# A change to a kernel

A Trainium2 kernel in Tile. Each change is traced through the code before it is run; then its result is given, and at the end why.

## The inputs

From the reference program:

~~~python
D_MODEL = 2048
BATCH = 1
SEQ = 256
DEPTH = 2
GRID_W = 64
HEAD_DIM = 128
ROPE_THETA = 500000.0
ROPE_DIM = HEAD_DIM // 4
NORM_EPS = 1e-6
NA_HEADS = 8
NA_KH_MAX = 8
NA_KW = 16
SW_Q_HEADS = 8
SW_KV_HEADS = 2
SW_WINDOW = 128
SW_BLOCK = 128
DIFF_HEADS = 8
Q_BLOCK = 128
MEM_LEN = 256
MEM_HEADS = 4
D_FF = 4 * D_MODEL
NA_W = NA_HEADS * HEAD_DIM
SW_QW = SW_Q_HEADS * HEAD_DIM
SW_KVW = SW_KV_HEADS * HEAD_DIM
EVEN_IN = 3 * NA_W + SW_QW + 2 * SW_KVW
EVEN_OUT = NA_W + SW_QW
DIFF_W = DIFF_HEADS * 2 * HEAD_DIM
ODD_IN = 3 * DIFF_W
MEM_W = MEM_HEADS * HEAD_DIM
N_EVEN = (DEPTH + 1) // 2
N_ODD = DEPTH // 2
kernel_name = "hybrid_natten_swa_diffattn_encoder"
_drawn_inputs = setup_inputs
def setup_inputs(seed: int = 0) -> dict:
    key = jax.random.key(seed)
    ks = jax.random.split(key, 32)
    f32 = jnp.float32
    def w(k, shape, fan_in):
        return jax.random.normal(k, shape, f32) * fan_in ** -0.5
    def gain(k, shape):
        return 1.0 + 0.05 * jax.random.normal(k, shape, f32)
    return {
        "x": jax.random.normal(ks[0], (BATCH, SEQ, D_MODEL), f32),
        "mem": jax.random.normal(ks[1], (BATCH, MEM_LEN, D_MODEL), f32),
        "even_w_in": w(ks[2], (N_EVEN, D_MODEL, EVEN_IN), D_MODEL),
        "even_w_out": w(ks[3], (N_EVEN, EVEN_OUT, D_MODEL), EVEN_OUT),
        "na_rpb": 0.5 * jax.random.normal(ks[4], (N_EVEN, NA_HEADS, 2 * NA_KH_MAX - 1, 2 * NA_KW - 1), f32),
        "sw_sinks": jax.random.normal(ks[5], (N_EVEN, SW_Q_HEADS), f32),
        "odd_w_in": w(ks[6], (N_ODD, D_MODEL, ODD_IN), D_MODEL),
        "odd_w_out": w(ks[7], (N_ODD, DIFF_W, D_MODEL), DIFF_W),
        "diff_lam_q1": 0.1 * jax.random.normal(ks[8], (N_ODD, HEAD_DIM), f32),
        "diff_lam_k1": 0.1 * jax.random.normal(ks[9], (N_ODD, HEAD_DIM), f32),
        "diff_lam_q2": 0.1 * jax.random.normal(ks[10], (N_ODD, HEAD_DIM), f32),
        "diff_lam_k2": 0.1 * jax.random.normal(ks[11], (N_ODD, HEAD_DIM), f32),
        "diff_subln_g": gain(ks[12], (N_ODD, 2 * HEAD_DIM)),
        "mix_pre_g": gain(ks[13], (DEPTH, D_MODEL)),
        "mix_post_g": gain(ks[14], (DEPTH, D_MODEL)),
        "mem_norm_g": gain(ks[15], (DEPTH, D_MODEL)),
        "mem_pre_g": gain(ks[16], (DEPTH, D_MODEL)),
        "mem_post_g": gain(ks[17], (DEPTH, D_MODEL)),
        "mem_wq": w(ks[18], (DEPTH, D_MODEL, MEM_W), D_MODEL),
        "mem_wk": w(ks[19], (DEPTH, D_MODEL, MEM_W), D_MODEL),
        "mem_wv": w(ks[20], (DEPTH, D_MODEL, MEM_W), D_MODEL),
        "mem_wo": w(ks[21], (DEPTH, MEM_W, D_MODEL), MEM_W),
        "mlp_pre_g": gain(ks[22], (DEPTH, D_MODEL)),
        "mlp_post_g": gain(ks[23], (DEPTH, D_MODEL)),
        "mlp_w_up": w(ks[24], (DEPTH, D_MODEL, D_FF), D_MODEL),
        "mlp_w_down": w(ks[25], (DEPTH, D_FF, D_MODEL), D_FF),
    }
def setup_inputs(seed=0):
    import zlib
    import numpy as np
    out = dict(_drawn_inputs(seed))
    spreads = {}
    factors = {'sw_sinks': 8.0,
     'diff_lam_q1': 4.38,
     'diff_lam_k1': 5.743,
     'diff_lam_q2': 4.481,
     'diff_lam_k2': 3.695,
     'diff_subln_g': 2.699}
    for name, (base, spread) in spreads.items():
        noise = np.random.default_rng([zlib.crc32(name.encode()), seed]).standard_normal(out[name].shape)
        drawn = base * np.exp(spread * noise) if base else spread * noise
        out[name] = __import__('jax').numpy.asarray(drawn.astype(out[name].dtype))
    for name, factor in factors.items():
        out[name] = (out[name] * factor).astype(out[name].dtype)
    return out
~~~

## The kernel

This version passes the check below.

~~~python
import heapq
import math
from contextlib import ExitStack
import numpy as np
import concourse.bass as bass
import concourse.tile as tile
from concourse import mybir
from concourse._compat import with_exitstack
F32 = mybir.dt.float32
F32R = mybir.dt.float32r
BF16 = mybir.dt.bfloat16
AF = mybir.ActivationFunctionType
ALU = mybir.AluOpType
AX = mybir.AxisListType
P = 128
D = 2048
S = 256
KT = D // P
NT = S // P
NEPS = 1e-6
DH = 128
SCALE = DH ** -0.5
NEG = -1.0e30
GRID_W = 64
NA_KW = 16
NW = 9
NPB = 2
X_SHIFT = 24
NG = 16
D_TR, D_EV, D_ROPE = 8, 3, 8
SW_GAP, SW_T, SW_M = 4, 8, 7
NA_GAP, NA_T, NA_M = 5, 14, 9
ME_GAP, ME_T, ME_M = 5, 9, 12
D_TRS, D_RMS, D_EVM, D_EVU, M_TR, M_GO = 4, 13, 11, 6, 11, 1
A_ROPE, A_NA, M_AT = 10, 1, 8
A_DF, DF_GAP, DF_T, DF_M, DF_O = 6, 5, 7, 4, 8
AHEAD = 4
L_MQ, L_MV, L_UP, L_Q = 6, 5, 8, 6
START = (2, 6, "AAAaABaBabbraBBabababbbab")
G_MIX, G_MEM, G_MLP, G_MN = 0, 2, 4, 6
LAM_INIT = 0.8 - 0.6 * math.exp(-0.3 * 1)
C_COS, C_SIN, C_SWM, C_NAM, C_ID, C_N = 0, 64, 128, 512, 576, 704
def shape_constants():
    inv = np.float32(1.0) / (
        np.float32(500000.0) ** (np.arange(0, 32, 2, dtype=np.float32) / np.float32(32))
    )
    ang = np.arange(S, dtype=np.float32)[:, None] * inv[None, :].astype(np.float32)
    cos, sin = np.cos(ang), np.sin(ang)
    c = np.zeros((P, C_N), np.float32)
    for t in range(NT):
        r = slice(t * P, (t + 1) * P)
        c[:, C_COS + t * 32 : C_COS + t * 32 + 32] = np.concatenate([cos[r], cos[r]], 1)
        c[:, C_SIN + t * 32 : C_SIN + t * 32 + 32] = np.concatenate([-sin[r], sin[r]], 1)
        q = np.arange(t * P, (t + 1) * P)[:, None]
        k = np.arange(S)[None, :]
        c[:, C_SWM + P * (1 - t) : C_SWM + P * (1 - t) + S] = np.where(np.abs(q - k) <= 128, 0.0, NEG)
    j = (np.arange(P) % GRID_W)[:, None]
    st = np.clip(j - NA_KW // 2, 0, GRID_W - NA_KW)
    col = np.arange(GRID_W)[None, :]
    c[:, C_NAM : C_NAM + GRID_W] = np.where((col >= st) & (col < st + NA_KW), 0.0, NEG)
    c[:, C_ID : C_ID + P] = np.eye(P, dtype=np.float32)
    return c
@with_exitstack
def trunk(
    ctx: ExitStack, tc, consts, x, mem, even_w_in, even_w_out, na_rpb, sw_sinks, odd_w_in, odd_w_out,
    diff_lam_q1, diff_lam_k1, diff_lam_q2, diff_lam_k2, diff_subln_g, mix_pre_g, mix_post_g,
    mem_norm_g, mem_pre_g, mem_post_g, mem_wq, mem_wk, mem_wv, mem_wo, mlp_pre_g, mlp_post_g,
    mlp_w_up, mlp_w_down, out,
):
    nc = tc.nc
    V, A, G, PE = nc.vector, nc.scalar, nc.gpsimd, nc.tensor
    keep = ctx.enter_context(tc.tile_pool(name="keep", bufs=1))
    shift = ctx.enter_context(tc.tile_pool(name="shift", bufs=1))
    shift.tile([P, X_SHIFT], F32, name="shift")
    wp = ctx.enter_context(tc.tile_pool(name="wp", bufs=NW))
    rawp = ctx.enter_context(tc.tile_pool(name="rawp", bufs=3))
    gp = ctx.enter_context(tc.tile_pool(name="gp", bufs=1))
    sb = ctx.enter_context(tc.tile_pool(name="sb", bufs=1))
    sm = ctx.enter_context(tc.tile_pool(name="sm", bufs=3))
    dr = ctx.enter_context(tc.tile_pool(name="dr", bufs=1, space=bass.MemoryType.DRAM))
    ps = ctx.enter_context(tc.tile_pool(name="ps", bufs=1, space=bass.MemoryType.PSUM))
    h = keep.tile([P, NT, D], F32, name="h")
    y = keep.tile([P, NT, D], F32, name="y")
    xT = keep.tile([P, KT, 2, NT, P], F32R, name="xT")
    cst = keep.tile([P, C_N], F32, name="cst")
    mhalf = keep.tile([P, 1], F32, name="mhalf")
    sink = keep.tile([P, 8], F32, name="sink")
    gains = keep.tile([P, P], F32, name="gains")
    rsm = keep.tile([P, NT], F32, name="rsm")
    nlam = keep.tile([P, 1], F32, name="nlam")
    ident = cst[:, C_ID : C_ID + P]
    def mm_ps():
        return ps.tile([P, 512], F32, tag="mm", bufs=3, name="mm")
    def tr_ps():
        return ps.tile([P, 512], F32, tag="tr", bufs=2, name="tr")
    def at_ps():
        return ps.tile([P, 512], F32, tag="at", bufs=3, name="at")
    def bcast_row(row, n):
        return bass.AP(tensor=row.tensor, offset=row.offset, ap=[[0, P], [1, n]])
    def gain(row):
        g = gp.tile([P, D], F32, tag="g", name="g")
        nc.sync.dma_start(g, bcast_row(row, D))
        return g
    pe = ctx.enter_context(tc.manual_schedule(engines={mybir.EngineType.PE}))
    class Line:
        def __init__(self):
            self.now, self.q, self.n = 0, [], 0
        def later(self, ticks, fn):
            self.n += 1
            heapq.heappush(self.q, (self.now + ticks, self.n, fn))
        def when(self, ticks, ready, fn):
            def go():
                if ready():
                    fn()
                else:
                    self.later(1, go)
            self.later(ticks, go)
        def tick(self):
            self.now += 1
            while self.q and self.q[0][0] <= self.now:
                heapq.heappop(self.q)[2]()
        def until(self, done):
            while not done():
                self.now, _, fn = heapq.heappop(self.q)
                fn()
    line = Line()
    class Weights:
        def __init__(self):
            self.specs, self.tiles, self.n, self.wait, self.open = [], {}, 0, [], set()
            self.goal, self.live = -1, 0
        def plan_in(self, src, n0, g, spare=(), gate=None):
            a = len(self.specs)
            for kp in range(8):
                tag = spare[kp] if kp < len(spare) else None
                self.specs.append((src, 2 * kp, n0, tag, gate if tag is not None else None, g))
            return a
        def plan_out(self, src, k0):
            a = len(self.specs)
            for n in range(4):
                for kp in range(2):
                    self.specs.append((src, k0 + 2 * kp, n * 512, None, None, None))
            return a
        def load(self, j):
            src, k0, n0, tag, _, g = self.specs[j]
            raw = rawp.tile([P, 2, 512], F32, tag="raw", name="raw")
            nc.sync.dma_start(
                raw, src[k0 * P : (k0 + 2) * P, n0 : n0 + 512].rearrange("(k p) n -> p k n", p=P)
            )
            if tag is None:
                w = wp.tile([P, 2, 2, 512], F32R, tag="w", name="w")
            else:
                w = sb.tile([P, 2, 2, 512], F32R, tag=tag, bufs=1, name="w")
            if g is None:
                A.copy(w[:, 0], raw)
                V.tensor_tensor(w[:, 1], raw, w[:, 0].bitcast(F32), ALU.subtract)
            else:
                for kk in range(2):
                    gk = gains[:, g * KT + k0 + kk : g * KT + k0 + kk + 1]
                    A.activation(w[:, 0, kk], raw[:, kk], AF.Copy, scale=gk)
                    V.scalar_tensor_tensor(
                        w[:, 1, kk], raw[:, kk], gk, w[:, 0, kk].bitcast(F32), ALU.mult, ALU.subtract
                    )
            self.tiles[j] = w
        def pump(self):
            while self.n < min(self.goal + 1, len(self.specs)):
                _, _, _, tag, g, _ = self.specs[self.n]
                if g is None or g in self.open:
                    if tag is None:
                        if self.live == NW:
                            return
                        self.live += 1
                    self.load(self.n)
                else:
                    self.wait.append(self.n)
                self.n += 1
        def upto(self, j):
            self.goal = max(self.goal, j)
            self.pump()
        def free(self, gate):
            self.open.add(gate)
            for j in self.wait:
                self.load(j)
            self.wait = []
        def get(self, j):
            self.upto(j + AHEAD)
            return self.tiles[j]
        def done(self, j):
            if self.specs[j][3] is not None:
                return
            self.live -= 1
            self.pump()
    W = Weights()
    class Issued:
        def __init__(self):
            self.at, self.keep, self.x, self.h = set(), [], {}, [0, 0]
        def wrote(self, tile_, t):
            self.at.add((id(tile_), t))
            self.keep.append(tile_)
        def has(self, *tiles):
            return all((id(a), t) in self.at for a in tiles for t in range(NT))
        def has_x(self, t, n, of_mem):
            return self.x[t, n] == ("mem" if of_mem else self.h[t])
    I = Issued()
    PAIRS = ((0, 0), (0, 1), (1, 0))
    def mm3(pt, lhs, rhs, first, last):
        for i, (a, b) in enumerate(PAIRS):
            PE.matmul(pt, lhs(a), rhs(b), start=first and i == 0, stop=last and i == 2)
    def xT_lhs(kt, t):
        return lambda a: xT[:, kt, a, t, :]
    def in_step(pt, u, kp, t):
        w = W.get(u + kp)
        line.until(lambda: I.has_x(t, kp // 2, W.specs[u + kp][5] >= G_MN))
        for kk in range(2):
            kt = 2 * kp + kk
            mm3(pt, xT_lhs(kt, t), lambda b: w[:, b, kk, :], kt == 0, kt == KT - 1)
            if kk == 1 and t == NT - 1:
                W.done(u + kp)
            line.tick()
    def in_block(u, evac, lag=0, between=None):
        pts = {}
        for i in range(8 + lag):
            for t, kp in enumerate((i, i - lag)):
                if not 0 <= kp < 8:
                    continue
                if kp == 0:
                    pts[t] = mm_ps()
                in_step(pts[t], u, kp, t)
                if kp == 7 and lag:
                    evac(t, pts[t])
                    if between is not None:
                        between(t)
        if not lag:
            for t in range(NT):
                evac(t, pts[t])
    def out_block(u, lt, first, done=None, stagger=False):
        def chunk(t, n):
            pt = mm_ps()
            for kt in range(4):
                w = W.get(u + 2 * n + kt // 2)
                mm3(
                    pt, lambda a: lt[:, a, kt, t * P : (t + 1) * P], lambda b: w[:, b, kt % 2, :],
                    kt == 0, kt == 3,
                )
                if kt % 2 == 1 and t == NT - 1:
                    W.done(u + 2 * n + kt // 2)
                line.tick()
            ysl = y[:, t, n * 512 : (n + 1) * 512]
            if done is not None:
                if first:
                    done(t, n, pt)
                else:
                    V.tensor_tensor(ysl, pt, ysl, ALU.add)
                    done(t, n, ysl)
            elif first:
                A.copy(ysl, pt)
            else:
                V.tensor_tensor(ysl, pt, ysl, ALU.add)
        order = [(t, n) for t in range(NT) for n in range(4)]
        for t, n in order if stagger else sorted(order, key=lambda x: x[1]):
            chunk(t, n)
    def sumsq(dst, src):
        j = sb.tile([P, 512], BF16, tag="junk", bufs=1, name="junk")
        A.activation(j[:, : src.shape[-1]], src, AF.Square, accum_out=dst)
    def inv_sqrt(b):
        r = sm.tile([P, 1], F32, tag="rr", name="rr", bufs=10)
        G.tensor_tensor(r, b, mhalf, ALU.pow)
        return r
    def rstd(ss, n, width):
        b = sm.tile([P, 1], F32, tag="rb", name="rb")
        if n > 1:
            V.tensor_reduce(b, ss[:, 0:n], AX.X, ALU.add)
        else:
            b = ss
        V.tensor_scalar(b, b, 1.0 / width, NEPS, ALU.mult, ALU.add)
        return inv_sqrt(b)
    def split_x(t, n, src):
        a, b = (xT[:, 4 * n : 4 * n + 4, i, t, :] for i in range(2))
        A.copy(a, src)
        V.tensor_tensor(b, src, a.bitcast(F32), ALU.subtract)
    def transposed(t, n):
        pt = tr_ps()
        for i in range(4):
            k = 4 * n + i
            PE.transpose(pt[:, i * P : (i + 1) * P], h[:, t, k * P : (k + 1) * P], ident)
        split_x(t, n, pt.rearrange("p (k c) -> p k c", c=P))
        I.x[t, n] = I.h[t]
    def rms_of_h(t):
        ss = sm.tile([P, 4], F32, tag="ss", name="ss")
        for n in range(4):
            sumsq(ss[:, n : n + 1], h[:, t, n * 512 : (n + 1) * 512])
        return rstd(ss, 4, D)
    class Leave:
        def __init__(self, post, pre, eps=None):
            self.post, self.pre, self.eps = post, pre, eps
            self.ss = [sm.tile([P, 4], F32, tag="ssl", name="ssl") for _ in range(NT)]
            self.part = [sm.tile([P, 1], F32, tag="part", name="part") for _ in range(NT)]
            self.next = [None] * NT
        def __call__(self, t, n, c):
            ss, part = self.ss[t], self.part[t]
            sumsq(ss[:, n : n + 1], c)
            ys = [y[:, t, m * 512 : (m + 1) * 512] for m in range(4)]
            if n == 3 and c.space != bass.MemoryType.PSUM:
                ys[3] = sb.tile([P, 512], F32, tag="p", bufs=NPB, name="y3")
            V.tensor_tensor(ys[n], c, self.post[:, n * 512 : (n + 1) * 512], ALU.mult)
            if n == 2:
                V.tensor_reduce(part, ss[:, 0:3], AX.X, ALU.add)
                e = NEPS if self.eps is None else self.eps[t]
                V.tensor_scalar(part, part, 1.0 / D, e, ALU.mult, ALU.add)
            if n < 3:
                return
            b = sm.tile([P, 1], F32, tag="rb", name="rb")
            V.tensor_scalar(b, ss[:, 3:4], 1.0 / D, part, ALU.mult, ALU.add)
            r = inv_sqrt(b)
            I.h[t] += 1
            for m in range(4):
                sl = slice(m * 512, (m + 1) * 512)
                V.scalar_tensor_tensor(h[:, t, sl], ys[m], r, h[:, t, sl], ALU.mult, ALU.add)
                if self.pre is None:
                    nc.sync.dma_start(out[0, t * P : (t + 1) * P, sl], h[:, t, sl])
                else:
                    line.later(D_TR + D_TRS * m, lambda m=m: transposed(t, m))
            if self.pre is not None:
                line.later(D_TR + D_RMS, lambda: self.next.__setitem__(t, rms_of_h(t)))
    def split_to(hi, lo, src):
        A.copy(hi, src)
        V.tensor_tensor(lo, src, hi.bitcast(F32), ALU.subtract)
    def scaled_split(dst, t, w, src, r):
        A.activation(dst[:, 0, t, :w], src, AF.Copy, scale=r)
        V.scalar_tensor_tensor(
            dst[:, 1, t, :w], src, r, dst[:, 0, t, :w].bitcast(F32), ALU.mult, ALU.subtract
        )
    def rope(tile_, t, nh):
        v = tile_.rearrange("p (h d) -> p h d", d=DH)
        cos = cst[:, C_COS + t * 32 : C_COS + t * 32 + 32].unsqueeze(1).broadcast_to([P, nh, 32])
        sin = cst[:, C_SIN + t * 32 : C_SIN + t * 32 + 32].unsqueeze(1).broadcast_to([P, nh, 32])
        u = sb.tile([P, 4, 32], F32, tag="rope", bufs=1, name="rope")
        V.tensor_tensor(u[:, :nh, 0:16], v[:, :nh, 16:32], sin[:, :, 0:16], ALU.mult)
        V.tensor_tensor(u[:, :nh, 16:32], v[:, :nh, 0:16], sin[:, :, 16:32], ALU.mult)
        V.tensor_tensor(v[:, :nh, 0:32], v[:, :nh, 0:32], cos, ALU.mult)
        V.tensor_tensor(v[:, :nh, 0:32], v[:, :nh, 0:32], u[:, :nh], ALU.add)
    def evac_T(dst, r, q=False, roped=0, width=512, ev=None):
        def f(t, pt):
            rt = r[t]
            assert rt is not None
            if q:
                rt = sm.tile([P, 1], F32, tag="rs", name="rs", bufs=4)
                V.tensor_scalar_mul(rt, r[t], SCALE)
            u = sb.tile([P, 512], F32, tag="q", bufs=2, name="q")
            A.activation(u[:, :width], pt[:, :width], AF.Copy, scale=rt)
            if roped:
                rope(u[:, :width], t, roped)
            def turn():
                tp = tr_ps()
                n = width // P
                for i in range(n):
                    PE.transpose(tp[:, i * P : (i + 1) * P], u[:, i * P : (i + 1) * P], ident)
                d = [dst[:, a, t, 0:n, :].rearrange("p k c -> p (k c)") for a in range(2)]
                split_to(d[0], d[1], tp[:, :width])
                I.wrote(dst, t)
            line.later(D_ROPE + t if roped else (D_EV if ev is None else ev) + t, turn)
        return f
    def evac_V(dst, r):
        def f(t, pt):
            assert r[t] is not None
            scaled_split(dst, t, 512, pt, r[t])
            I.wrote(dst, t)
        return f
    def qT_tile():
        return sb.tile([P, 2, NT, 4, P], F32R, tag="qT", bufs=1, name="qT")
    def kT_tile():
        return sb.tile([P, 2, NT, 4, P], F32R, tag="kT", bufs=1, name="kT")
    def v_tile():
        return sb.tile([P, 2, NT, 512], F32R, tag="v", bufs=1, name="v")
    def lt_tile(tag="lt"):
        return sb.tile([P, 2, 4, S], F32R, tag=tag, bufs=1, name="lt")
    def scores(qT, qh, kT, kh):
        sc = at_ps()
        for t in range(NT):
            mm3(sc[:, t * S : (t + 1) * S], lambda a: qT[:, a, t, qh, :], lambda b: kT[:, b, :, kh, :], True, True)
        return sc
    def softmax(sc, bias=None, snk=None):
        p = sb.tile([P, NT, S], F32, tag="p", bufs=NPB, name="p")
        m = sm.tile([P, NT], F32, tag="m", name="m")
        scv = sc.rearrange("p (t k) -> p t k", t=NT)
        if bias is not None:
            for t in range(NT):
                init = snk if snk is not None else 3.0 * NEG
                V.tensor_tensor_reduce(
                    p[:, t], scv[:, t], bias(t), 1.0, init, ALU.add, ALU.max, m[:, t : t + 1]
                )
        else:
            V.tensor_reduce(m, scv, AX.X, ALU.max)
        nm = sm.tile([P, NT], F32, tag="nm", name="nm")
        V.tensor_scalar_mul(nm, m, -1.0)
        s = sm.tile([P, NT], F32, tag="s", name="s")
        for t in range(NT):
            A.activation(
                p[:, t], (p if bias is not None else scv)[:, t], AF.Exp, bias=nm[:, t : t + 1],
                accum_out=s[:, t : t + 1],
            )
        if snk is not None:
            e = sm.tile([P, NT], F32, tag="e", name="e")
            A.activation(e, nm, AF.Exp, bias=snk)
            V.tensor_tensor(s, s, e, ALU.add)
        r = sm.tile([P, NT], F32, tag="r", name="r")
        V.reciprocal(r, s)
        return p, r
    def p_T(p, tag="pT"):
        pT = sb.tile([P, 2, NT, S], F32R, tag=tag, bufs=2 if tag == "pT" else 1, name="pT")
        tp = at_ps()
        for t in range(NT):
            for kt in range(NT):
                PE.transpose(tp[:, kt * S + t * P : kt * S + (t + 1) * P], p[:, t, kt * P : (kt + 1) * P], ident)
        d = [pT[:, a].rearrange("p k q -> p (k q)") for a in range(2)]
        split_to(d[0], d[1], tp)
        return pT
    class Heads:
        def __init__(self, qT, kT, kh, v, vh, bias=None, snk=None, tags=("pT",) * 4, lag=(5, 7, 3)):
            self.lag = lag
            self.a = (qT, kT, kh, v, vh, bias, snk, tags)
            self.lt, self.n, self.pT = None, 0, [None] * 4
        def probs(self, i):
            qT, kT, kh, v, vh, bias, snk, tags = self.a
            b = bias(i) if bias is not None else None
            sc = scores(qT, i, kT, kh(i))
            p, r = softmax(sc, b, snk(i) if snk is not None else None)
            for t in range(NT):
                V.tensor_scalar_mul(p[:, t], p[:, t], r[:, t : t + 1])
            def turn():
                self.pT[i] = p_T(p, tags[i])
            line.later(self.lag[1], turn)
        def mix(self, i):
            v, vh = self.a[3], self.a[4]
            if self.lt is None:
                self.lt = lt_tile()
            o = at_ps()
            for kt in range(NT):
                mm3(
                    o[:, :S], lambda a: v[:, a, kt, vh(i) * DH : (vh(i) + 1) * DH],
                    lambda b: self.pT[i][:, b, kt, :], kt == 0, kt == NT - 1,
                )
            split_to(self.lt[:, 0, i, :], self.lt[:, 1, i, :], o[:, :S])
            self.n += 1
        def start(self, at, mix=True):
            qT, kT, v = self.a[0], self.a[1], self.a[3]
            for i in range(4):
                line.when(at + self.lag[0] * i, lambda: I.has(qT, kT), lambda i=i: self.probs(i))
                if mix:
                    line.when(
                        at + sum(self.lag[1:]) + self.lag[0] * i,
                        lambda i=i: self.pT[i] is not None and I.has(v), lambda i=i: self.mix(i),
                    )
            return self
        def finish(self):
            line.until(lambda: self.n == 4)
            return self.lt
    V.memset(mhalf, -0.5)
    w_in, w_out, o_in, o_out = even_w_in[0], even_w_out[0], odd_w_in[0], odd_w_out[0]
    U = {"kv": W.plan_in(w_in, 4096, G_MIX)}
    nc.sync.dma_start(ident, consts[:, C_ID : C_ID + P])
    graw = sb.tile([P, P], F32, tag="q", bufs=2, name="graw")
    for i, a in enumerate((mix_pre_g, mem_pre_g, mlp_pre_g, mem_norm_g)):
        nc.sync.dma_start(graw[32 * i : 32 * i + 32, :], a.rearrange("l (k p) -> (l k) p", p=P))
    def load_x(t, eng, ns):
        for n in ns:
            sl = slice(n * 512, (n + 1) * 512)
            eng.dma_start(h[:, t, sl], x[0, t * P : (t + 1) * P, sl])
    load_x(0, nc.scalar, (0, 1))
    gp_ = at_ps()
    PE.transpose(gp_[:, :P], graw, ident)
    V.tensor_copy(gains, gp_[:, :P])
    U["qs0"] = W.plan_in(w_in, 3072, G_MIX)
    U["qs1"] = W.plan_in(w_in, 3584, G_MIX)
    U["os0"] = W.plan_out(w_out, 8)
    U["qa0"] = W.plan_in(w_in, 0, G_MIX)
    U["os1"] = W.plan_out(w_out, 12)
    U["ka0"] = W.plan_in(w_in, 1024, G_MIX)
    U["va0"] = W.plan_in(w_in, 2048, G_MIX)
    U["qa1"] = W.plan_in(w_in, 512, G_MIX)
    U["oa0"] = W.plan_out(w_out, 0)
    U["ka1"] = W.plan_in(w_in, 1536, G_MIX)
    U["va1"] = W.plan_in(w_in, 2560, G_MIX)
    def plan_rest(l, o):
        U["mk", l] = W.plan_in(mem_wk[l], 0, G_MN + l)
        U[o] = W.plan_out(w_out if l == 0 else o_out, 4 if l == 0 else 12)
        U["mq", l] = W.plan_in(mem_wq[l], 0, G_MEM + l, ("v",), ("mq", l))
        U["mv", l] = W.plan_in(mem_wv[l], 0, G_MN + l)
        U["mo", l] = W.plan_out(mem_wo[l], 0)
        U["up", l, 0] = W.plan_in(mlp_w_up[l], 0, G_MLP + l, ("qT", "kT", "v"), ("up", l))
        for g in range(NG):
            if g + 1 < NG:
                U["up", l, g + 1] = W.plan_in(mlp_w_up[l], 512 * (g + 1), G_MLP + l)
            U["dn", l, g] = W.plan_out(mlp_w_down[l], 4 * g)
    plan_rest(0, "oa1")
    U["q", 0] = W.plan_in(o_in, 0, G_MIX + 1, ("lt", "kT", "v"), "odd")
    for b in range(4):
        if b == 0:
            U["k", 0] = W.plan_in(o_in, 2048, G_MIX + 1)
        U["v", b] = W.plan_in(o_in, 4096 + 512 * b, G_MIX + 1)
        if b < 3:
            U["q", b + 1] = W.plan_in(o_in, 512 * (b + 1), G_MIX + 1)
            U["k", b + 1] = W.plan_in(o_in, 2048 + 512 * (b + 1), G_MIX + 1)
            U["o", b] = W.plan_out(o_out, 4 * b)
    plan_rest(1, "o3")
    memT = dr.tile([P, NT, KT, P], F32, name="memT")
    RSM = [rsm[:, t : t + 1] for t in range(NT)]
    mss = [sm.tile([P, 4], F32, tag="ss", name="ss") for _ in range(NT)]
    def mem_transposed(t, n):
        c = sb.tile([P, 512], F32, tag="q", bufs=2, name="mc")
        nc.sync.dma_start(c, mem[0, t * P : (t + 1) * P, n * 512 : (n + 1) * 512])
        def turn():
            sumsq(mss[t][:, n : n + 1], c)
            tp = tr_ps()
            for i in range(4):
                PE.transpose(tp[:, i * P : (i + 1) * P], c[:, i * P : (i + 1) * P], ident)
            d = sb.tile([P, 4, P], F32, tag="mt", bufs=2, name="mt")
            A.copy(d.rearrange("p k c -> p (k c)"), tp)
            nc.sync.dma_start(memT[:, t, 4 * n : 4 * n + 4, :], d)
            if n == 3:
                V.tensor_copy(RSM[t], rstd(mss[t], 4, D))
                I.wrote(memT, t)
        line.later(6, turn)
    def mem_x(t, n):
        d = sb.tile([P, 4, P], F32, tag="mt", bufs=2, name="mt")
        nc.sync.dma_start(d, memT[:, t, 4 * n : 4 * n + 4, :])
        split_x(t, n, d)
        I.x[t, n] = "mem"
    def mem_k(l):
        kT = kT_tile()
        line.until(lambda: I.has(memT))
        for n in range(4):
            for t in range(NT):
                mem_x(t, n)
        in_block(U["mk", l], evac_T(kT, RSM, ev=D_EVM))
        return kT
    def mem_and_mlp(l, R, kT, nxt):
        qT = qT_tile()
        def between(t):
            for n in range(4):
                mem_x(t, n)
        in_block(U["mq", l], evac_T(qT, R, q=True, ev=D_EVM), lag=L_MQ, between=between)
        v = v_tile()
        hd = Heads(qT, kT, lambda i: i, v, lambda i: i, tags=("pT", "pT", "qT", "kT"), lag=(ME_GAP, ME_T, ME_M)).start(M_AT, mix=False)
        in_block(U["mv", l], evac_V(v, RSM), lag=L_MV)
        for i in range(4):
            line.until(lambda: hd.pT[i] is not None)
            hd.mix(i)
        lv = Leave(gain(mem_post_g[l : l + 1]), G_MLP + l)
        hd.finish()
        W.free(("up", l))
        out_block(U["mo", l], hd.lt, True, lv, stagger=True)
        R = lv.next
        def split_u(ut, j, pts):
            s = sb.tile([P, 512], F32, tag="p", bufs=NPB, name="s")
            for i, pt in enumerate(pts):
                e = sb.tile([P, S], F32, tag="ue", bufs=2, name="ue")
                A.copy(e, pt[:, S:])
                V.tensor_tensor(s[:, i * S : (i + 1) * S], pt[:, :S], e, ALU.add)
            A.activation(s, s, AF.Relu)
            A.activation(s, s, AF.Square)
            d = [ut[:, a, j : j + 2, :].rearrange("p k c -> p (k c)") for a in range(2)]
            split_to(d[0], d[1], s)
        def up(g):
            ut = lt_tile(("lt", "qT")[g % 2])
            if g == 0:
                left = [0, 1]
                def ev(t, pt):
                    q = sb.tile([P, 512], F32, tag="q", bufs=2, name="u")
                    A.activation(q, pt, AF.Relu)
                    def turn():
                        tp = tr_ps()
                        for i in range(4):
                            PE.transpose(tp[:, i * P : (i + 1) * P], q[:, i * P : (i + 1) * P], ident)
                        s = sb.tile([P, 512], F32, tag="p", bufs=NPB, name="s")
                        A.activation(s, tp, AF.Square)
                        sv = s.rearrange("p (k c) -> p k c", c=P)
                        split_to(ut[:, 0, :, t * P : (t + 1) * P], ut[:, 1, :, t * P : (t + 1) * P], sv)
                    line.later(D_EVU, turn)
                in_block(U["up", l, 0], ev, lag=L_UP)
                return ut
            pts = [at_ps() for _ in range(3)] + [mm_ps()]
            for kp in range(8):
                w = W.get(U["up", l, g] + kp)
                for t in range(NT):
                    line.until(lambda: I.has_x(t, kp // 2, False))
                for part in (0, 1) if kp % 2 == 0 else (1, 0):
                    for nt in range(4):
                        for kk in range(2):
                            wn = w[:, part, kk, nt * P : (nt + 1) * P]
                            both = xT[:, 2 * kp + kk].rearrange("p a t c -> p (a t c)")
                            if part == 0:
                                PE.matmul(
                                    pts[nt], wn, both, start=kp + kk == 0, stop=kp == 7 and kk == 1
                                )
                            else:
                                PE.matmul(pts[nt][:, :S], wn, both[:, :S], start=False, stop=False)
                        if nt % 2 == 1:
                            line.tick()
                W.done(U["up", l, g] + kp)
            for b in range(2):
                split_u(ut, 2 * b, pts[2 * b : 2 * b + 2])
            return ut
        uts = {0: up(0)}
        lv = None
        for g in range(NG):
            if g + 1 < NG:
                uts[g + 1] = up(g + 1)
            last = g == NG - 1
            if last and l == 0:
                W.free("odd")
            if last:
                eps = []
                for r in R:
                    q = sm.tile([P, 1], F32, tag="r2", name="r2")
                    V.tensor_tensor(q, r, r, ALU.mult)
                    V.reciprocal(q, q)
                    V.tensor_scalar(q, q, q, NEPS, ALU.mult, ALU.mult)
                    eps.append(q)
                lv = Leave(gain(mlp_post_g[l : l + 1]), nxt, eps)
            out_block(U["dn", l, g], uts.pop(g), g == 0, lv, stagger=last)
        return lv.next
    R = [None] * NT
    scr = dr.tile([8, GRID_W, 465], F32, name="scr")
    rp = na_rpb.rearrange("o h a x -> (o h) (a x)")
    def na_bias(hh):
        bt = sb.tile([P, 6, GRID_W], F32, tag="bias", bufs=2, name="bias")
        o = scr[0:1, 0:1, 0:1]
        for i in range(2):
            off = o.offset + hh * GRID_W * 465 + (5 - i) * 31 + 15
            nc.sync.dma_start(
                bt[i * GRID_W : (i + 1) * GRID_W],
                bass.AP(tensor=o.tensor, offset=off, ap=[[464, GRID_W], [31, 6], [1, GRID_W]]),
            )
        m = cst[:, C_NAM : C_NAM + GRID_W].unsqueeze(1).broadcast_to([P, 6, GRID_W])
        V.tensor_tensor(bt, bt, m, ALU.add)
        bv = bt.rearrange("p u c -> p (u c)")
        return lambda t: bv[:, (2 - 2 * t) * GRID_W : (2 - 2 * t) * GRID_W + S]
    def sw_bias(i):
        return lambda t: cst[:, C_SWM + P * (1 - t) : C_SWM + P * (1 - t) + S]
    kTs, vs = kT_tile(), v_tile()
    turn_k = evac_T(kTs, R, roped=2, width=256)
    def ev_kv(t, pt):
        turn_k(t, pt)
        scaled_split(vs, t, 256, pt[:, 256:512], R[t])
        I.wrote(vs, t)
    pts = [mm_ps() for _ in range(NT)]
    W.upto(0)
    load_x(0, nc.sync, (2, 3))
    W.upto(START[0])
    load_x(1, nc.sync, (0, 1, 2, 3))
    W.upto(START[1])
    nc.sync.dma_start(cst[:, :C_ID], consts[:, :C_ID])
    nc.sync.dma_start(sink, bcast_row(sw_sinks, 8))
    W.upto(7)
    steps, done_ = [0, 0], [0, 0]
    for c in START[2]:
        t = int(c.lower() == "b")
        if c in "AB":
            transposed(t, steps[t])
            steps[t] += 1
        elif c == "r":
            for t in range(NT):
                R[t] = rms_of_h(t)
        else:
            in_step(pts[t], U["kv"], done_[t], t)
            done_[t] += 1
    for t in range(NT):
        ev_kv(t, pts[t])
    qT = qT_tile()
    in_block(U["qs0"], evac_T(qT, R, q=True, roped=4))
    nc.sync.dma_start(scr, bass.AP(tensor=rp.tensor, offset=rp.offset, ap=[[465, 8], [0, GRID_W], [1, 465]]))
    def sw(b, qT):
        return Heads(
            qT, kTs, lambda i: b, vs, lambda i: b, sw_bias, lambda i: sink[:, 4 * b + i : 4 * b + i + 1],
            lag=(SW_GAP, SW_T, SW_M),
        ).start(A_ROPE)
    def na(b, qT, kT, v):
        return Heads(qT, kT, lambda i: i, v, lambda i: i, lambda i: na_bias(4 * b + i), lag=(NA_GAP, NA_T, NA_M)).start(A_NA)
    hd = sw(0, qT)
    qT = qT_tile()
    in_block(U["qs1"], evac_T(qT, R, q=True, roped=4))
    out_block(U["os0"], hd.finish(), True)
    hd = sw(1, qT)
    qT = qT_tile()
    in_block(U["qa0"], evac_T(qT, R, q=True))
    out_block(U["os1"], hd.finish(), False)
    for t in range(NT):
        for n in range(4):
            line.later(M_TR * (4 * t + n) + M_GO, lambda t=t, n=n: mem_transposed(t, n))
    kT, v = kT_tile(), v_tile()
    in_block(U["ka0"], evac_T(kT, R))
    in_block(U["va0"], evac_V(v, R))
    hd = na(0, qT, kT, v)
    qT = qT_tile()
    in_block(U["qa1"], evac_T(qT, R, q=True))
    out_block(U["oa0"], hd.finish(), False)
    kT, v = kT_tile(), v_tile()
    in_block(U["ka1"], evac_T(kT, R))
    in_block(U["va1"], evac_V(v, R))
    hd = na(1, qT, kT, v)
    kT = mem_k(0)
    lv = Leave(gain(mix_post_g[0:1]), G_MEM)
    hd.finish()
    W.free(("mq", 0))
    out_block(U["oa1"], hd.lt, False, lv, stagger=True)
    R = mem_and_mlp(0, lv.next, kT, G_MIX + 1)
    lamv = keep.tile([P, 4], F32, name="lamv")
    for i, a in enumerate((diff_lam_q1, diff_lam_q2, diff_lam_k1, diff_lam_k2)):
        nc.sync.dma_start(lamv[:, i : i + 1], a.rearrange("o d -> d o"))
    ones = sb.tile([P, P], F32, tag="mt", bufs=2, name="ones")
    V.memset(ones, 1.0)
    lprod = sm.tile([P, 2], F32, tag="lprod", name="lprod")
    V.tensor_tensor(lprod, lamv[:, 0:2], lamv[:, 2:4], ALU.mult)
    subg = keep.tile([P, 256], F32, name="subg")
    nc.sync.dma_start(subg, bcast_row(diff_subln_g, 256))
    V.tensor_scalar_mul(subg, subg, 1.0 - LAM_INIT)
    def lam():
        lp = at_ps()
        PE.matmul(lp[:, 0:2], ones, lprod, start=True, stop=True)
        le = sm.tile([P, 2], F32, tag="le", name="le")
        A.activation(le, lp[:, 0:2], AF.Exp)
        V.tensor_scalar(nlam, le[:, 0:1], -1.0, -LAM_INIT, ALU.mult, ALU.add)
        V.tensor_tensor(nlam, nlam, le[:, 1:2], ALU.add)
    class DiffHeads:
        def __init__(self, qT, kT, v):
            self.a, self.lt, self.n = (qT, kT, v), None, 0
        def start(self, at):
            for i in range(2):
                self.head(i, at + DF_GAP * i)
            return self
        def finish(self):
            line.until(lambda: self.n == 2)
            return self.lt
        def head(self, i, at):
            qT, kT, v = self.a
            pr, st = [], {}
            def probs(mp):
                pr.append(softmax(scores(qT, 2 * i + mp, kT, 2 * i + mp)))
                if mp == 0:
                    return
                (p0, r0), (p1, r1) = pr
                c2 = sm.tile([P, NT], F32, tag="c2", name="c2")
                V.tensor_scalar_mul(c2, r1, nlam)
                for t in range(NT):
                    V.tensor_scalar_mul(p1[:, t], p1[:, t], c2[:, t : t + 1])
                    V.scalar_tensor_tensor(p0[:, t], p0[:, t], r0[:, t : t + 1], p1[:, t], ALU.mult, ALU.add)
            def turn():
                st["pT"] = p_T(pr[0][0])
            def mix():
                pT = st["pT"]
                o = at_ps()
                for t in range(NT):
                    for kt in range(NT):
                        mm3(
                            o[:, t * S : (t + 1) * S], lambda a: pT[:, a, kt, t * P : (t + 1) * P],
                            lambda b: v[:, b, kt, i * 256 : (i + 1) * 256], kt == 0, kt == NT - 1,
                        )
                on = st["on"] = sb.tile([P, NT, 256], F32, tag="mt", bufs=2, name="on")
                for t in range(NT):
                    ot = o[:, t * S : (t + 1) * S]
                    ss = sm.tile([P, 1], F32, tag="sso", name="sso")
                    sumsq(ss, ot)
                    V.scalar_tensor_tensor(on[:, t], ot, rstd(ss, 1, 256), subg, ALU.mult, ALU.mult)
            def turn_o():
                if self.lt is None:
                    self.lt = lt_tile()
                tp = tr_ps()
                for t in range(NT):
                    for e in range(2):
                        PE.transpose(
                            tp[:, e * S + t * P : e * S + (t + 1) * P], st["on"][:, t, e * P : (e + 1) * P], ident
                        )
                d = [self.lt[:, a, 2 * i : 2 * i + 2, :].rearrange("p k c -> p (k c)") for a in range(2)]
                split_to(d[0], d[1], tp)
                self.n += 1
            line.when(at, lambda: I.has(qT, kT), lambda: probs(0))
            line.when(at + 1, lambda: len(pr) == 1, lambda: probs(1))
            line.when(at + DF_T, lambda: len(pr) == 2, turn)
            line.when(at + DF_T + DF_M, lambda: "pT" in st and I.has(v), mix)
            line.when(at + DF_T + DF_M + DF_O, lambda: "on" in st, turn_o)
    qT, kT, v = qT_tile(), kT_tile(), v_tile()
    in_block(U["q", 0], evac_T(qT, R, q=True, roped=4), lag=L_Q)
    lam()
    in_block(U["k", 0], evac_T(kT, R, roped=4))
    for b in range(4):
        in_block(U["v", b], evac_V(v, R))
        hd = DiffHeads(qT, kT, v).start(A_DF)
        if b < 3:
            qT = qT_tile()
            in_block(U["q", b + 1], evac_T(qT, R, q=True, roped=4))
            kT = kT_tile()
            in_block(U["k", b + 1], evac_T(kT, R, roped=4))
            out_block(U["o", b], hd.finish(), b == 0)
            v = v_tile()
        else:
            kT = mem_k(1)
            lv = Leave(gain(mix_post_g[1:2]), G_MEM + 1)
            hd.finish()
            W.free(("mq", 1))
            out_block(U["o3"], hd.lt, False, lv, stagger=True)
    mem_and_mlp(1, lv.next, kT, None)
_INS = [
    "x", "mem", "even_w_in", "even_w_out", "na_rpb", "sw_sinks", "odd_w_in", "odd_w_out",
    "diff_lam_q1", "diff_lam_k1", "diff_lam_q2", "diff_lam_k2", "diff_subln_g", "mix_pre_g", "mix_post_g",
    "mem_norm_g", "mem_pre_g", "mem_post_g", "mem_wq", "mem_wk", "mem_wv", "mem_wo", "mlp_pre_g",
    "mlp_post_g", "mlp_w_up", "mlp_w_down",
]
def kernel(**inputs):
    import concourse.bacc as _bacc
    import concourse.tile as _tile
    from concourse.bass_utils import run_bass_kernel_spmd as _run
    nc = _bacc.Bacc("TRN2", target_bir_lowering=False, num_devices=1, dynamic_dma_scratch_size=1024)
    arrays = {"consts": shape_constants()}
    for name in _INS:
        arrays[name] = np.ascontiguousarray(inputs[name])
    aps = {
        k: nc.dram_tensor(f"in_{k}", a.shape, mybir.dt.from_np(a.dtype), kind="ExternalInput").ap()
        for k, a in arrays.items()
    }
    out = nc.dram_tensor("out", (1, S, D), F32, kind="ExternalOutput").ap()
    with _tile.TileContext(nc) as tc:
        trunk(tc, out=out, **aps)
    r = _run(nc, [{f"in_{k}": a for k, a in arrays.items()}], core_ids=[0])
    return r.results[0]["out"]
~~~

## The check

Each version is built for the chip and then run in the instruction-level simulator with its race detector on. The run must end, and the outputs must be finite and agree with the reference within bounds. A version can fail by a data race, a semaphore race, a deadlock, NaN or inf, wrong values, a read of memory that it has not written, or a refusal by the build. The simulator fills memory that was never written with NaN and refuses most reads of bytes that still belong to an earlier tile. Tile gives a tile its slot at its first write; tiles of one tag take their slots in the order in which the code first writes them, while other ready work may be reordered; a deadlock over slots is found when the kernel is built. The race detector takes semaphore waits and drains, with what follows from them, as order. Queue order serves between TensorE's matmuls and transposes, except in the row-tile case below; on another engine it does not order a compute instruction's write after an earlier compute instruction's read, whatever the distance. It also counts as data races, when nothing orders them, two engines on one PSUM bank and 32-partition quadrant, reads included; two matmuls from different row tiles of one tiling mode into one bank and quadrant; and two Pool instructions in which different Q7 cores both read or both write the same 16 partitions, the cores being counted from each operand's start partition. A wait on an engine's compute instruction covers its earlier compute instructions. Most reads of SBUF or PSUM bytes last written under another tensor's name are refused, padding included.

## Change 1, to the kernel above

~~~diff
--- before.py
+++ after.py
@@ -127,7 +127,7 @@
     class Weights:
         def __init__(self):
             self.specs, self.tiles, self.n, self.wait, self.open = [], {}, 0, [], set()
-            self.goal, self.live = -1, 0
+            self.goal, self.live, self.raws = -1, 0, {}
         def plan_in(self, src, n0, g, spare=(), gate=None):
             a = len(self.specs)
             for kp in range(8):
@@ -140,12 +140,17 @@
                 for kp in range(2):
                     self.specs.append((src, k0 + 2 * kp, n * 512, None, None, None))
             return a
-        def load(self, j):
-            src, k0, n0, tag, _, g = self.specs[j]
-            raw = rawp.tile([P, 2, 512], F32, tag="raw", name="raw")
+        def fetch(self, j):
+            src, k0, n0 = self.specs[j][:3]
+            raw = self.raws[j] = rawp.tile([P, 2, 512], F32, tag="raw", name="raw")
             nc.sync.dma_start(
                 raw, src[k0 * P : (k0 + 2) * P, n0 : n0 + 512].rearrange("(k p) n -> p k n", p=P)
             )
+        def load(self, j):
+            src, k0, n0, tag, _, g = self.specs[j]
+            if j not in self.raws:
+                self.fetch(j)
+            raw = self.raws.pop(j)
             if tag is None:
                 w = wp.tile([P, 2, 2, 512], F32R, tag="w", name="w")
             else:
@@ -457,6 +462,7 @@
     V.memset(mhalf, -0.5)
     w_in, w_out, o_in, o_out = even_w_in[0], even_w_out[0], odd_w_in[0], odd_w_out[0]
     U = {"kv": W.plan_in(w_in, 4096, G_MIX)}
+    W.fetch(0)
     nc.sync.dma_start(ident, consts[:, C_ID : C_ID + P])
     graw = sb.tile([P, P], F32, tag="q", bufs=2, name="graw")
     for i, a in enumerate((mix_pre_g, mem_pre_g, mlp_pre_g, mem_norm_g)):
~~~

### Trace

1. The diff, hunk by hunk. Hunk 1 adds a Python dict `self.raws = {}` next to `goal` and `live`. Hunk 2 cuts `load` in two: `fetch(j)` makes the `raw` tile (pool `rawp`, tag `raw`, 3 slots) and issues its `nc.sync.dma_start`; `load(j)` calls `fetch` if `j` is absent, pops the tile, then splits it into `w`. Hunk 3 calls `W.fetch(0)` right after `plan_in` for "kv", ahead of the `ident` DMA. No PSUM bank, engine operand, shape or pool size is altered.

2. Hunk 1: is the dict there before use? `W = Weights()` runs `__init__`, and the tuple assignment has three targets and three values, `-1, 0, {}`. The first use is `W.fetch(0)`, far later. Closed.

3. Hunk 2, unpacking. `plan_in` appends `(src, 2 * kp, n0, tag, gate..., g)`, six fields, and `plan_out` also appends six. `[:3]` gives `src, k0, n0`. `load` still unpacks six and needs `k0` for `gk = gains[:, g * KT + k0 + kk : ...]`, `tag` and `g`. No name that moved into `fetch` is missing from the rest of `load`; `raw` is rebound by `pop`.

4. Does spec 0 exist at the early call, and are its indices inside the source? `U["kv"]` was planned on the line before, so `specs[0] = (w_in, 0, 4096, None, None, 0)`. The read is rows 0:256, columns 4096:4608. `EVEN_IN` is 3*1024 + 1024 + 2*256 = 4608, so the slice ends exactly at the edge. The rearranged source is [128, 2, 512], the shape of `raw`. In bounds.

5. Can the pre-fetched tile be fetched twice, or the wrong tile be split? `raws` is {0: raw0} after the call. `W.upto(0)` sets goal 0, `pump` sees n = 0, tag None, live 0 against NW = 9, and calls `load(0)`: 0 is in `raws`, no second DMA, pop leaves {}. `load(1)` finds nothing, fetches and pops at once. A middle trip, a gated spec such as the first of "mq", goes through `free` to `load(j)`, where fetch and pop again are adjacent. The last spec of `dn` behaves the same. Each j is loaded once, since `n` advances once per spec and `wait` is emptied.

6. Slots of tag `raw`: is the order of first writes changed in a way that jams? Before: raw0, raw1, raw2, ... by DMA. Now: raw0 earlier, then raw1 at `W.upto(START[0])`, raw2, raw3. The sequence inside the tag is identical. raw0 takes slot 0 and keeps it until `A.activation(w[:, 0, kk], raw[:, kk], ...)` and the `V.scalar_tensor_tensor` pair have read it. raw1 and raw2 take the other two; raw3 waits for raw0's readers. Do those readers depend on anything behind raw3?

7. Readers of raw0 need `gains`, which comes from the four `graw` DMAs, the `ident` DMA, one PE transpose into `gp_` and `V.tensor_copy(gains, gp_[:, :P])`. All are issued after `fetch(0)` but before `load(0)` and need no `raw` slot. `graw` takes a slot of tag `q`, untouched. The `w` tile takes one of nine free slots. So no cycle forms: raw0 merely holds its slot longer, while the other two are unused.

8. Is `gains` read before being written? `load(0)` remains at `W.upto(0)`, after the copy in the code, so the dependency is tracked as read-after-write. Only the DMA moved, and it reads an ExternalInput and writes `raw0`, with no reader of `gains` in it.

9. Data order of the moved DMA. The Trainium skill, in "DMA: Bandwidth & Descriptors", states that DMAs on one queue are not ordered at completion and that the completion semaphore is the order. Here every consumer of `raw0` is an ACT or VectorE instruction whose access to the same tile is recorded, so a wait on that DMA is generated however far apart they stand. The neighbours on the sync queue are `ident` and `graw` loads, which write other tiles. No shared bytes.

10. PE is scheduled manually: did its order change? `fetch` issues no PE instruction, and `in_step`, `line.tick` and `transposed` are called as before. Semaphore waits come from the same dependency edges. Space: `rawp` stays at 3 slots of 4096 bytes per partition.

11. Weighing. The riskiest new access is the early write of `raw0`, held across the gain setup; `raw = self.raws.pop(j)` hands exactly that tile to its only split, and the split's tracked reads wait for the DMA. The arithmetic is unaltered. No fault was found; the forecast is a pass.

Verdict before the run: it passes the check (chance of passing: 97 in 100).

### Result

The version passed the check.

## Why change 1 passed

A near version read memory that it had not written, or went out of bounds:

~~~text
RuntimeError: Attempt to read data for sbuf tensor gains_88 (id: 12) accessed memory that's uninitialized
~~~

From that version to this one:

~~~diff
--- before.py
+++ after.py
@@ -128,5 +128,5 @@
         def __init__(self):
             self.specs, self.tiles, self.n, self.wait, self.open = [], {}, 0, [], set()
-            self.goal, self.live = -1, 0
+            self.goal, self.live, self.raws = -1, 0, {}
         def plan_in(self, src, n0, g, spare=(), gate=None):
             a = len(self.specs)
@@ -141,10 +141,15 @@
                     self.specs.append((src, k0 + 2 * kp, n * 512, None, None, None))
             return a
-        def load(self, j):
-            src, k0, n0, tag, _, g = self.specs[j]
-            raw = rawp.tile([P, 2, 512], F32, tag="raw", name="raw")
+        def fetch(self, j):
+            src, k0, n0 = self.specs[j][:3]
+            raw = self.raws[j] = rawp.tile([P, 2, 512], F32, tag="raw", name="raw")
             nc.sync.dma_start(
                 raw, src[k0 * P : (k0 + 2) * P, n0 : n0 + 512].rearrange("(k p) n -> p k n", p=P)
             )
+        def load(self, j):
+            src, k0, n0, tag, _, g = self.specs[j]
+            if j not in self.raws:
+                self.fetch(j)
+            raw = self.raws.pop(j)
             if tag is None:
                 w = wp.tile([P, 2, 2, 512], F32R, tag="w", name="w")
@@ -458,5 +463,5 @@
     w_in, w_out, o_in, o_out = even_w_in[0], even_w_out[0], odd_w_in[0], odd_w_out[0]
     U = {"kv": W.plan_in(w_in, 4096, G_MIX)}
-    W.upto(0)
+    W.fetch(0)
     nc.sync.dma_start(ident, consts[:, C_ID : C_ID + P])
     graw = sb.tile([P, P], F32, tag="q", bufs=2, name="graw")
~~~

The weak place is the scale operand in `load`. For the "kv" specs `g` is `G_MIX`, so `A.activation(w[:, 0, kk], raw[:, kk], AF.Copy, scale=gk)` and the `V.scalar_tensor_tensor` after it read columns of `gains`. The only writer of those bytes is `V.tensor_copy(gains, gp_[:, :P])`, which follows the `graw` loads and the transpose.

The near version calls `W.upto(0)` straight after `plan_in`. That runs all of `load(0)`, so the reads of `gains` stand in the code before its writer, and no earlier write exists for them to depend on. The message names tensor `gains_88` as uninitialized. It does not name the reader, which is likely the `A.activation` or its VectorE partner.

Here the early call is `W.fetch(0)`. It makes `raw` and issues its DMA from `w_in` only. The split stays in `load(0)`, reached at the later `W.upto(0)` after the `tensor_copy`, and `raw = self.raws.pop(j)` hands it the same tile without a second DMA.

The deciding rule comes from the code and the message: a tile read as a scale or scalar operand, as `gains` is here, must have a writer placed before its first read. The early `raw0` holds one of three slots, and nothing between the fetch and its readers asks for another.

The trace in hindsight. The forecast was right, decided by steps 7 and 8: the split still follows the copy into `gains`, and the producers of `gains` need no `raw` slot.

Step 5 is false in "the first of "mq", goes through `free` to `load(j)`". Before `W.free(("mq", 0))` the goal reaches only the last "mk" spec plus `AHEAD` = 4, which is index 3 of "oa1". "mq" begins 8 specs after the start of "oa1", so `wait` is empty and `pump` loads it through the open gate. Either path fetches and pops together, so the conclusion holds.

The result settles, for this build and simulator, the doubts on the longer-held slot and on the moved DMA. A chip run is not run.

To carry over. When a load is moved ahead of setup code, separate its DMA from the compute that consumes it, and check that every other operand of that compute, here `gains`, is written in the code before the compute, and that the setup needs no slot the early tile holds.
